# A change to a kernel

A Trainium2 kernel in Tile. Each change is traced through the code before it is run; then its result is given, and at the end why.

## The inputs

From the reference program:

~~~python
D_MODEL = 1024
BATCH = 1
SEQ = 256
DEPTH = 4
GRID_W = 64
CTX_LEN = 256
N_MIXERS = 4
BLOCK = 128
EPS = 1e-6
ROPE_BASE = 10000.0
ADALN_CHUNKS = 6
ATT_HEADS = 16
ATT_KV_HEADS = 4
ATT_GROUP = ATT_HEADS // ATT_KV_HEADS
ATT_HEAD_DIM = D_MODEL // ATT_HEADS
ATT_IN_DIM = (ATT_HEADS + 2 * ATT_KV_HEADS) * ATT_HEAD_DIM
WINDOW = 128
SSM_D_INNER = 2 * D_MODEL
SSM_HEAD_DIM = 64
SSM_HEADS = SSM_D_INNER // SSM_HEAD_DIM
SSM_GROUPS = 4
SSM_HPG = SSM_HEADS // SSM_GROUPS
SSM_STATE = 128
SSM_CONV = 5
SSM_CONV_DIM = SSM_D_INNER + 2 * SSM_GROUPS * SSM_STATE
SSM_IN_DIM = SSM_D_INNER + SSM_CONV_DIM + 2 * SSM_HEADS
ML_HEADS = 8
ML_QK_DIM = D_MODEL // (2 * ML_HEADS)
ML_V_DIM = D_MODEL // ML_HEADS
ML_IN_DIM = 2 * ML_HEADS * ML_QK_DIM + 2 * ML_HEADS * ML_V_DIM + 4 * ML_HEADS
MLA_HEADS = 16
MLA_Q_RANK = D_MODEL // 4
MLA_KV_RANK = D_MODEL // 4
MLA_NOPE = 64
MLA_ROPE = 32
MLA_V = 64
MLA_IN_DIM = MLA_Q_RANK + MLA_KV_RANK + MLA_ROPE
MOE_GROUPS = 4
~~~

The reference program's inputs, by name, type and shape:

~~~text
x: float32 [1, 256, 1024]
c: float32 [1, 1024]
ctx: float32 [1, 256, 1024]
c_ctx: float32 [1024]
norm1_g: float32 [4, 1024]
norm2_g: float32 [4, 1024]
w_mod: float32 [4, 1024, 6144]
b_mod: float32 [4, 6144]
moe_w_group: float32 [4, 1024, 4]
moe_b_group: float32 [4, 4]
moe_w_expert: float32 [4, 1024, 16]
moe_b_expert: float32 [4, 16]
moe_w_gate: float32 [4, 16, 1024, 256]
moe_w_up: float32 [4, 16, 1024, 256]
moe_w_down: float32 [4, 16, 256, 1024]
attn_w_in: float32 [1, 1024, 1536]
attn_sink: float32 [1, 16]
attn_w_out: float32 [1, 1024, 1024]
ssm_w_in: float32 [1, 1024, 5184]
ssm_conv_w: float32 [1, 5, 3072]
ssm_conv_b: float32 [1, 3072]
ssm_dt_bias: float32 [1, 2, 32]
ssm_a_log: float32 [1, 2, 32]
ssm_d: float32 [1, 2, 32]
ssm_norm_g: float32 [1, 2048]
ssm_w_out: float32 [1, 2048, 1024]
mlstm_w_in: float32 [1, 1024, 3104]
mlstm_gate_b: float32 [1, 4, 8]
mlstm_norm_g: float32 [1, 1024]
mlstm_w_out: float32 [1, 1024, 1024]
mla_w_in: float32 [1, 1024, 544]
mla_q_norm_g: float32 [1, 256]
mla_w_q_up: float32 [1, 256, 1536]
mla_kv_norm_g: float32 [1, 256]
mla_w_kv_up: float32 [1, 256, 2048]
mla_w_out: float32 [1, 1024, 1024]
final_norm_g: float32 [1024]
~~~

## The kernel

This version passes the check below. Parts that the changes do not touch are left out, as marked.

~~~python
from collections import deque
from contextlib import ExitStack
import concourse.bass as bass
import concourse.tile as tile
from concourse import mybir
F32 = mybir.dt.float32
F32R = mybir.dt.float32r
BF = mybir.dt.bfloat16
I32 = mybir.dt.int32
AF = mybir.ActivationFunctionType
OP = mybir.AluOpType
AX = mybir.AxisListType
PSUM = bass.MemoryType.PSUM
DRAM = bass.MemoryType.DRAM
D = 1024
EPS = 1e-6
NEG = -1.0e30
TINY = 1.0e-37
class Trunk:
    def __init__(self, ctx, tc, I, K, out, slots=128, opts=None):
        self.ctx, self.tc, self.nc, self.I, self.K, self.out = ctx, tc, tc.nc, I, K, out
        self.o = dict(ring=4, wl=9, manual=False, stop=None)
        self.o.update(opts or {})
        self.C = slots
        self.fq = deque()
    def setup(self):
        ctx, tc, nc, o = self.ctx, self.tc, self.nc, self.o
        self.const = ctx.enter_context(tc.tile_pool(name="const", bufs=1))
        self.S = ctx.enter_context(tc.tile_pool(name="small", bufs=4))
        self.H = ctx.enter_context(tc.tile_pool(name="stream", bufs=1))
        self.P = ctx.enter_context(tc.tile_pool(name="psum", bufs=1, space=PSUM))
        self.DR = ctx.enter_context(tc.tile_pool(name="dram", bufs=1, space=DRAM))
        if o["manual"]:
            ctx.enter_context(tc.manual_schedule())
        I, K = self.I, self.K
        self.X = [self.const.tile([128, D], F32, name=f"x{t}") for t in range(4)]
        cc = self.const.tile([128, 2, 8], F32, name="cc")
# ... lines 38 to 40 left out
        ij = self.const.tile([128, 128], F32, name="vrows", bufs=2)
        nc.gpsimd.iota(ij, pattern=[[1, 128]], base=0, channel_multiplier=-1,
                       allow_small_or_imprecise_dtypes=True)
        def mask(op, dt, name):
            m = self.const.tile([128, 128], dt, name=name)
            nc.vector.tensor_scalar(m, ij, 0.0, None, op0=op)
            return m
# ... lines 48 to 52 left out
        self.onesb = self.const.tile([128, 128], BF, name="onesb")
        nc.vector.memset(self.onesb, 1.0)
        self.onesf = self.const.tile([128, 128], F32, name="onesf")
        nc.vector.memset(self.onesf, 1.0)
        self.mhalf = self.const.tile([128, 1], F32, name="mhalf")
        nc.gpsimd.memset(self.mhalf, -0.5)
        self.mjle = self.const.tile([128, 128], BF, name="mjle")
        nc.vector.tensor_scalar(self.mjle, ij, 0.0, NEG, op0=OP.is_gt, op1=OP.mult)
        self.mjge = self.const.tile([128, 128], BF, name="mjge")
        nc.vector.tensor_scalar(self.mjge, ij, 0.0, NEG, op0=OP.is_lt, op1=OP.mult)
        th = self.const.tile([128, 2, 8], F32, name="cth")
        nc.scalar.activation(th, cc, AF.Tanh, scale=0.5)
        nc.vector.tensor_scalar(th, th, 0.5, 0.5, op0=OP.mult, op1=OP.add)
        self.cs = self.const.tile([128, 8, 32], F32, name="cs")
# ... lines 67 to 69 left out
        self.slot = self.const.tile([128, 128], BF, name="slot")
        nc.gpsimd.iota(self.slot, pattern=[[1, 128]], base=0, channel_multiplier=0,
                       allow_small_or_imprecise_dtypes=True)
        self.thr = self.const.tile([128, 4, 4], F32, name="thr")
# ... lines 74 to 76 left out
        self.tokv = self.const.tile([128, 4, 2, 3], BF, name="tokv")
# ... lines 78 to 81 left out
        self.odd = self.const.tile([128, 8, 2], F32, name="odd")
        nc.gpsimd.iota(self.odd, pattern=[[0, 8], [64, 2]], base=0, channel_multiplier=0,
                       allow_small_or_imprecise_dtypes=True)
        self.rb = self.const.tile([128, 4, 20], F32, name="rb")
        nc.gpsimd.dma_start(self.rb[:, :, 0:4], I["moe_b_group"].unsqueeze(0).to_broadcast([128, 4, 4]))
        nc.gpsimd.dma_start(self.rb[:, :, 4:20], I["moe_b_expert"].unsqueeze(0).to_broadcast([128, 4, 16]))
        self.flag = self.const.tile([128, 1], F32, name="flag")
        nc.vector.memset(self.flag, float(self.o.get("force", 0)))
        gr = self.const.tile([128, 128], F32, name="vrows", bufs=2)[:32]
        nc.scalar.dma_start(gr, I["norm1_g"].rearrange("i (j p) -> (i j) p", p=128))
        ps = self.P.tile([128, 512], F32, name="tr", bufs=2)
        nc.tensor.transpose(ps[:, :32], gr, self.ident[:32, :32])
        self.n1 = self.const.tile([128, 4, 8], F32, name="n1")
        nc.vector.tensor_copy(self.n1, ps[:, :32].rearrange("p (i j) -> p i j", j=8))
    def vectors(self):
# ... lines 97 to 99 left out
        T = lambda nm, shape: self.const.tile(shape, F32, name=nm)
        self.cw, self.ng, self.dsk = T("cw", [128, 144]), T("ng", [128, 16]), T("dskip", [128, 16])
        r0, r1 = (self.const.tile([128, 128], F32, name="vrows", bufs=2)[:n] for n in (120, 44))
# ... lines 103 to 135 left out
    def load_x(self):
        for t in range(4):
            src = self.I["ctx"] if t < 2 else self.I["x"]
            self.nc.scalar.dma_start(self.X[t], src[0, (t % 2) * 128:(t % 2 + 1) * 128, :])
    def wload(self, src, shape):
        t = self.H.tile([128, 2048], F32, name="w", bufs=self.o["ring"])
        n = 1
        for s in shape[1:]:
            n *= s
        v = t[:, :n]
        if len(shape) == 3:
            v = v.rearrange("p (a b) -> p a b", b=shape[2])
        self.nc.sync.dma_start(v, src)
        return v
    def pool(self, name, side="left"):
        return self.tc.tile_pool(name=name, bufs=1, reuse_waits="tile", side=side)
    def acc(self):
        return self.P.tile([128, 512], F32, name="acc", bufs=3)
    def tr(self):
        return self.P.tile([128, 512], F32, name="tr", bufs=2)
    def core(self):
        return self.P.tile([128, 512], F32, name="core", bufs=2)
    def split(self, pool, w, shape, name="split", bufs=3):
        hi = pool.tile(shape, F32R, name=name + "_hi", bufs=bufs)
        lo = pool.tile(shape, F32R, name=name + "_lo", bufs=bufs)
        self.nc.scalar.activation(hi, w, AF.Copy)
        self.nc.vector.tensor_sub(lo, w, hi)
        return hi, lo
    def mm3(self, ps, a, b, start, stop):
        mm = self.nc.tensor.matmul
        mm(ps, a[0], b[0], start=start, stop=False)
        mm(ps, a[0], b[1], start=False, stop=False)
        mm(ps, a[1], b[0], start=False, stop=stop)
    def mod_round(self, i, r):
        nc, I = self.nc, self.I
        st = {}
        def step(j):
            if j == 0:
                st["ps"] = self.P.tile([128, 512], F32, name="wm", bufs=1)
                st["b"] = (self.const if r == 2 else self.lay).tile([128, 512], F32, name=f"mod{r}", bufs=1)
# ... lines 176 to 186 left out
        def fin():
            m = st["b"]
            nc.vector.tensor_add(m, st["ps"], m)
            if r == 0:
# ... lines 191 to 193 left out
                A = self.S.tile([128, 2, 8], F32, name="A1", bufs=2)
                B = self.S.tile([128, 2, 8], F32, name="B1", bufs=2)
# ... lines 196 to 204 left out
            if r == 2:
                n2 = self.lay.tile([128, 512], F32, name="mod0")[:64]
# ... lines 207 to 210 left out
            lat = (self.const if r == 2 else self.lay).tile([128, 512], F32, name=f"lat{r}", bufs=1)
# ... lines 212 to 216 left out
    def mod_rows(self, pool, name, r, k):
        rows = []
        for s in range(2):
            d = pool.tile([128, D], F32, name=f"{name}{s}")
            for h in range(2):
                g = 32 * (2 * k + h)
                self.nc.gpsimd.partition_broadcast(d[:, h * 512:(h + 1) * 512], self.mod[r][s][g:g + 1, :])
            rows.append(d)
        return rows
    def fill(self, n=1):
        for _ in range(n):
            if self.fq:
                self.fq.popleft()()
    def drain(self):
        while self.fq:
            self.fq.popleft()()
    def rstd(self, x, junk, n=D):
        nc = self.nc
        ss = self.S.tile([128, 1], F32, name="ss")
        nc.scalar.activation(junk, x, AF.Square, accum_out=ss)
        v = self.S.tile([128, 1], F32, name="var")
        nc.vector.tensor_scalar(v, ss, 1.0 / n, EPS, op0=OP.mult, op1=OP.add)
        r = self.S.tile([128, 1], F32, name="rstd")
        self.last_pow = nc.gpsimd.tensor_tensor(r, v, self.mhalf, op=OP.pow)
        return r
    def norm1(self, pool, hpool=None):
        nc = self.nc
        hpool = hpool or pool
        self.hhi = [hpool.tile([128, 2, 512], F32R, name=f"hhi{q}") for q in range(4)]
        self.hlo = [hpool.tile([128, 2, 512], F32R, name=f"hlo{q}") for q in range(4)]
        for t in range(4):
            s = t // 2
            xn = pool.tile([128, D], F32, name="xn", bufs=2)
            r = self.rstd(self.X[t], xn)
            nc.vector.tensor_scalar(xn, self.X[t], r, None, op0=OP.mult)
            for h in range(2):
# ... lines 253 to 256 left out
                hf = pool.tile([128, 4, 128], F32, name="hf", bufs=2)
# ... lines 258 to 273 left out
    def h(self, j, c0=0, c1=512):
        return self.hhi[j // 2][:, j % 2, c0:c1], self.hlo[j // 2][:, j % 2, c0:c1]
    def wcols(self, w, c0, n, k0=0, kn=8):
        return [self.wload(w[(k0 + q) * 128:(k0 + q + 4) * 128, c0:c0 + n].rearrange("(j p) n -> p j n", p=128),
                           [128, 4, n]) for q in range(0, kn, 4)]
    def blk(self, pool, tiles, c, n=256, **kw):
        r = []
        for v in tiles:
            hi, lo = self.split(pool, v[:, :, c:c + n], [128, 4, n], **kw)
            r += [(hi[:, j, :], lo[:, j, :]) for j in range(4)]
        return r
    def blocks(self, pool, w, c0, n, k0=0, kn=8, **kw):
        for a in range(0, n, 512):
            m = min(512, n - a)
            tiles = self.wcols(w, c0 + a, m, k0, kn)
            for b in range(0, m, 256):
                yield (a + b) // 256, self.blk(pool, tiles, b, **kw)
    def rows_proj(self, ps, W, t):
        for j in range(8):
            self.mm3(ps, self.h(j, t * 128, (t + 1) * 128), W[j], j == 0, j == 7)
    def residual(self, pool, ps, t, c0, scale=None, last=False, bufs=2):
        nc = self.nc
        tmp = pool.tile([128, 512], F32, name="restmp", bufs=bufs)
        g = self.g1[t // 2][:, c0:c0 + 512]
        if scale is None:
            nc.vector.tensor_mul(tmp, ps, g)
        else:
            nc.vector.scalar_tensor_tensor(tmp, ps, scale, g, op0=OP.mult, op1=OP.mult)
        x = self.X[t][:, c0:c0 + 512]
        (nc.vector if last else nc.gpsimd).tensor_add(x, x, tmp)
    def out_proj(self, pool, w, lhs, tiles, k0=0, nk=8, scale=None, name="wo", bufs=5, kc=2, rb=2):
        nc = self.nc
        for nb in range(2):
            W = []
            for v in self.wcols(w, nb * 512, 512, k0, nk):
                for q in range(0, 4, kc):
                    hi, lo = (pool.tile([128, kc, 512], F32R, name=name + n, bufs=bufs) for n in "hl")
# ... lines 311 to 318 left out
    def route(self, pool, keep, i, tiles, C, dense=False):
        nc, I, T = self.nc, self.I, len(tiles)
        n = T * 128
        wr = pool.tile([128, 8, 96], F32, name="wr")
# ... lines 323 to 325 left out
        hd = None if dense else self.DR.tile([n, D], F32, name=f"hd{i}")
        hT = []
        pr = self.core()
        for ti, t in enumerate(tiles):
            s = t // 2
            h2 = pool.tile([128, D], F32, name="h2", bufs=4)
# ... lines 332 to 336 left out
            hT.append(pool.tile([128, 8, 128], F32, name="h2T", bufs=4 if dense else 2))
# ... lines 338 to 348 left out
        S = lambda nm, shape, dt=F32: pool.tile([128, *shape], dt, name=nm)
# ... lines 350 to 352 left out
        def ranks(v, m, nm):
            d = S(nm + "d", [m, 4, 4])
            nc.vector.tensor_tensor(d, v.unsqueeze(2).to_broadcast([128, m, 4, 4]),
                                    v.unsqueeze(3).to_broadcast([128, m, 4, 4]), op=OP.subtract)
            nc.vector.tensor_tensor(d, d, self.thr.unsqueeze(1).to_broadcast([128, m, 4, 4]), op=OP.is_ge)
            r = S(nm + "r", [m, 4])
            nc.vector.tensor_reduce(r, d, axis=AX.X, op=OP.add)
            return r
        G = lg[:, :, 0:4]
# ... lines 362 to 374 left out
        def weights():
# ... lines 376 to 381 left out
            v = S("pickv", [T, 2, 16])
            nc.vector.tensor_mul(v, a12, lg[:, :, 4:20].unsqueeze(2).to_broadcast([128, T, 2, 16]))
            m = S("pickm", [T, 2])
            nc.vector.tensor_reduce(m, v, axis=AX.X, op=OP.add)
            w = keep.tile([128, 2, T], F32, name="pickw")
            self.w1, self.w2 = w[:, 0, :], w[:, 1, :]
            nc.vector.tensor_sub(self.w2, m[:, :, 1], m[:, :, 0])
            nc.scalar.activation(self.w2, self.w2, AF.Exp)
            nc.vector.scalar_tensor_tensor(den, self.w2, 1.0, den, op0=OP.add, op1=OP.mult)
            nc.vector.reciprocal(self.w1, den)
            nc.vector.tensor_mul(self.w2, self.w2, self.w1)
        if dense:
# ... lines 394 to 396 left out
            for k, w in enumerate((self.w1, self.w2)):
                nc.vector.tensor_mul(a12[:, :, k, :], a12[:, :, k, :], w.unsqueeze(2).to_broadcast([128, T, 16]))
            nc.vector.tensor_add(self.comb, a12[:, :, 0, :], a12[:, :, 1, :])
            return
# ... lines 401 to 408 left out
        U = 16 // par
        ev = S("ev", [T * 2, U, 3], BF)
        au = a12.rearrange("p t k e -> p (t k) e")
        if par == 2:
            av = S("av", [T * 2, U])
            nc.vector.tensor_reduce(av, au.rearrange("p t (u q) -> p t u q", q=2), axis=AX.X, op=OP.add)
            au = av
        nc.vector.tensor_mul(ev, au.unsqueeze(3).to_broadcast([128, T * 2, U, 3]),
                             self.tokv[:, :T].rearrange("p t k c -> p (t k) c").unsqueeze(2).to_broadcast([128, T * 2, U, 3]))
        place = pp[:, :16 * T].rearrange("p (t e) -> p t e", e=16)
        if par == 2:
            far = S("far", [T, 16])
            nc.vector.tensor_scalar(far, place, float(C), 200.0, op0=OP.is_ge, op1=OP.mult)
            nc.vector.tensor_add(far, far, self.odd.rearrange("p a b -> p (a b)").unsqueeze(1).to_broadcast([128, T, 16]))
            nc.vector.tensor_add(far, far, place)
            place = far
        pk = S("pk", [T, 2, 16])
        nc.vector.tensor_mul(pk, a12, place.unsqueeze(2).to_broadcast([128, T, 2, 16]))
        ps = S("ps", [T * 2])
        nc.vector.tensor_reduce(ps, pk.rearrange("p t k e -> p (t k) e"), axis=AX.X, op=OP.add)
        oh = S("oh", [T * 2, 128], BF)
        for q in range(0, T * 2, 4):
            nc.vector.tensor_tensor(oh[:, q:q + 4], self.slot.unsqueeze(1).to_broadcast([128, 4, 128]),
                                    ps[:, q:q + 4].unsqueeze(2).to_broadcast([128, 4, 128]), op=OP.is_equal)
        pl = self.core()
        for q in range(T * 2):
# ... lines 435 to 440 left out
        self.gi, self.si = (keep.tile([128, U], I32, name=k) for k in ("gi", "si"))
# ... lines 442 to 450 left out
    def experts_dense(self, pool, i, tiles):
        nc, I = self.nc, self.I
        acc = [pool.tile([128, D], F32, name=f"dacc{ti}") for ti in range(len(tiles))]
# ... lines 454 to 477 left out
    def gated(self, pool, pg):
        nc = self.nc
        a = pool.tile([128, 256], F32, name="act", bufs=2)
        nc.scalar.activation(a, pg[:, :256], AF.Tanh, scale=0.5)
        nc.vector.scalar_tensor_tensor(a, a, 1.0, pg[:, :256], op0=OP.add, op1=OP.mult)
        nc.vector.scalar_tensor_tensor(a, a, 0.5, pg[:, 256:], op0=OP.mult, op1=OP.mult)
        return a
    def act_T(self, pool, a, split=False):
# ... lines 486 to 490 left out
        if split:
            ah, al = (pool.tile([128, 2, 128], F32R, name="actT" + k, bufs=2) for k in "hl")
# ... lines 493 to 495 left out
        aT = pool.tile([128, 2, 128], F32, name="actT", bufs=2)
        nc.scalar.activation(aT, v, AF.Copy)
        return aT
    def eload(self, src):
        pool, name, bufs = self.rings[self.ne % len(self.rings)]
        self.ne += 1
        t = pool.tile([128, 2048], F32, name=name, bufs=bufs)
        self.nc.sync.dma_start(t, src)
        return t
    def expert_weights(self, i, e):
        I = self.I
        return (self.eload(I["moe_w_gate"][i, e].rearrange("(p j) f -> p (j f)", j=8)),
                self.eload(I["moe_w_up"][i, e].rearrange("(p j) f -> p (j f)", j=8)),
                self.eload(I["moe_w_down"][i, e].rearrange("(p j) d -> p (j d)", j=2)))
    def experts(self, pool, i, tiles, C, yd):
# ... lines 511 to 513 left out
        xgs = [pool.tile([128, D], F32, name=f"xg{k}") for k in range(2)]
# ... lines 515 to 517 left out
        def lo_part(lo, v, hi):
            cnt[0] += 1
            (nc.gpsimd if cnt[0] % 4 == 0 else nc.vector).tensor_sub(lo, v, hi)
        def chunk(parts):
            hi = pool.tile([128, 2, 512], F32R, name="ehi", bufs=4)
            lo = pool.tile([128, 2, 512], F32R, name="elo", bufs=4)
            for k, v in enumerate(parts):
                nc.scalar.activation(hi[:, k, :], v, AF.Copy)
                lo_part(lo[:, k, :], v, hi[:, k, :])
            return hi, lo
        def fetch(u):
# ... lines 529 to 532 left out
            if par == 1:
                x = [pool.tile([128, 8, 128], F32R, name="xT" + k, bufs=2) for k in "hl"]
            else:
                x = pool.tile([128, 8, 128], F32, name="xT", bufs=2)
# ... lines 537 to 567 left out
        def down(u, wd, a):
# ... lines 569 to 582 left out
            y = pool.tile([128, D], F32, name="y", bufs=2)
# ... lines 584 to 588 left out
        U = 16 // par
# ... lines 590 to 597 left out
    def combine(self, yd, tiles):
        nc = self.nc
        for ti, t in enumerate(tiles):
            y = self.wload(yd[ti * 256:(ti + 1) * 256, :].rearrange("(p k) d -> p k d", k=2), [128, 2, D])
            ya, yb = y[:, 0, :], y[:, 1, :]
            nc.scalar.activation(ya, ya, AF.Copy, scale=self.w1[:, ti:ti + 1])
            nc.vector.scalar_tensor_tensor(ya, yb, self.w2[:, ti:ti + 1], ya, op0=OP.mult, op1=OP.add)
            nc.vector.tensor_mul(ya, ya, self.g2[t // 2])
            x = self.X[t]
            nc.gpsimd.tensor_add(x[:, :384], x[:, :384], ya[:, :384])
            nc.vector.tensor_add(x[:, 384:], x[:, 384:], ya[:, 384:])
    def attn(self):
        nc, I, K = self.nc, self.I, self.K
        w_in = I["attn_w_in"][0]
        with ExitStack() as right, ExitStack() as left:
            pa = right.enter_context(self.pool("a_core", "right"))
            kz = [pa.tile([128, 2, 512], F32, name=f"kz{a}") for a in range(2)]
            vr = pa.tile([128, 4, 256], F32, name="vr")
            qT = [[pa.tile([128, 2, 512], F32, name=f"qT{a}{g}") for g in range(2)] for a in range(2)]
# ... lines 617 to 631 left out
    def attn_proj(self, pool, w_in, kz, vr, qT):
        nc, I, K = self.nc, self.I, self.K
        cosd = pool.tile([128, 2, 64], F32, name="cosd")
        sind = pool.tile([128, 2, 64], F32, name="sind")
        nc.gpsimd.dma_start(cosd, K["rope64_cos"].rearrange("(t p) d -> p t d", p=128))
        nc.gpsimd.dma_start(sind, K["rope64_sin"].rearrange("(t p) d -> p t d", p=128))
        def rope(dst, src, t, nh):
            if t < 2:
                nc.scalar.activation(dst, src, AF.Copy)
                return
            c = cosd[:, t - 2, :].unsqueeze(1).to_broadcast([128, nh, 64])
            m = pool.tile([128, nh, 64], F32, name="ropetmp", bufs=2)
            nc.vector.tensor_mul(m, src, c)
            for h in range(2):
                sn = sind[:, t - 2, h * 32:(h + 1) * 32].unsqueeze(1).to_broadcast([128, nh, 32])
                nc.vector.tensor_mul(dst[:, :, h * 32:(h + 1) * 32], src[:, :, (1 - h) * 32:(2 - h) * 32], sn)
            nc.vector.tensor_add(dst, dst, m)
        self.norm1(pool)
        heads = lambda v: v.rearrange("p (h d) -> p h d", d=64)
        for nb, W in self.blocks(pool, w_in, D, 512):
            for t in range(4):
# ... lines 653 to 658 left out
                kr = pool.tile([128, 256], F32, name="kr", bufs=2)
# ... lines 660 to 668 left out
        for kv, W in self.blocks(pool, w_in, 0, D):
            if kv % 2 == 0:
                qrs = [pool.tile([128, 4, 2, 64], F32, name=f"qr{t}") for t in range(4)]
# ... lines 672 to 690 left out
    def attn_core(self, pool, pout, kz, vr, qT):
        nc, I = self.nc, self.I
        sink = pool.tile([128, 16], F32, name="sink")
        nc.gpsimd.dma_start(sink, I["attn_sink"][0:1, :].to_broadcast([128, 16]))
        nsink = pool.tile([128, 16], F32, name="nsink")
        nc.vector.tensor_scalar(nsink, sink, -1.0, None, op0=OP.mult)
        ohi = [pout.tile([128, 2, 512], F32R, name=f"ohi{v}") for v in range(4)]
        olo = [pout.tile([128, 2, 512], F32R, name=f"olo{v}") for v in range(4)]
        for t in range(4):
            nk = 2 if t < 2 else 4
            tok = slice(t * 128, (t + 1) * 128)
            for kv in range(4):
                PT = [pool.tile([128, 2, 4, 128], F32, name="PT", bufs=4) for _ in range(nk // 2)]
                nm = pool.tile([128, 4], F32, name="nm", bufs=3)
                sm = pool.tile([128, 4], F32, name="sm", bufs=3)
                es = pool.tile([128, 4], F32, name="es", bufs=3)
                pr = []
                for g in range(4):
# ... lines 709 to 716 left out
                    mx = self.S.tile([128, 1], F32, name="mx")
                    nc.vector.tensor_reduce(mx, ps[:, :nk * 128], axis=AX.X, op=OP.max)
                    nc.vector.tensor_scalar(nm[:, g:g + 1], mx, -0.125, nsink[:, hd:hd + 1], op0=OP.mult, op1=OP.min)
                    p = pool.tile([128, 512], F32, name="p", bufs=8)
                    nc.scalar.activation(p[:, :nk * 128], ps[:, :nk * 128], AF.Exp, bias=nm[:, g:g + 1], scale=0.125,
                                         accum_out=sm[:, g:g + 1])
                    pr.append(p)
                nc.vector.tensor_add(es, nm, sink[:, 4 * kv:4 * kv + 4])
                nc.scalar.activation(es, es, AF.Exp)
                nc.vector.tensor_add(sm, sm, es)
                nc.vector.reciprocal(sm, sm)
# ... lines 728 to 750 left out
    def ssm(self):
        with self.pool("s_h") as ph:
            with self.pool("s_pre") as pool:
                self.norm1(pool, ph)
                self.ssm_gates(pool, ph)
            with self.pool("s_late") as pl, self.pool("s_mid") as pm, self.pool("s_main") as pool:
                self.ssm_main(pool, pl, pm)
    def split8(self, pool, tiles, cols, m, name, bufs):
        hi = pool.tile([128, 8, m], F32R, name=name + "_hi", bufs=bufs)
        lo = pool.tile([128, 8, m], F32R, name=name + "_lo", bufs=bufs)
        for q, v in enumerate(tiles):
            k = slice(4 * q, 4 * q + 4)
            self.nc.scalar.activation(hi[:, k, :], v[:, :, cols], AF.Copy)
            self.nc.vector.tensor_sub(lo[:, k, :], v[:, :, cols], hi[:, k, :])
        return hi, lo
    def cols_proj(self, ps, W):
        for j in range(8):
            self.mm3(ps, (W[0][:, j, :], W[1][:, j, :]), self.h(j), j == 0, j == 7)
    def log1p_exp_neg_abs(self, pool, x, name):
        nc = self.nc
        n, m = x.shape
        e = pool.tile([n, m], F32, name=name + "e")
        u = pool.tile([n, m], F32, name=name + "u")
        nc.scalar.activation(e, x, AF.Abs)
        nc.scalar.activation(e, e, AF.Exp, scale=-1.0)
        nc.vector.tensor_scalar(u, e, 1.0, None, op0=OP.add)
        nc.vector.scalar_tensor_tensor(e, u, -1.0, e, op0=OP.add, op1=OP.subtract)
        nc.scalar.activation(u, u, AF.Ln)
        nc.vector.tensor_sub(u, u, e)
        return u
    def ssm_gates(self, pool, keep):
# ... lines 782 to 784 left out
        W = self.split8(pool, tiles, slice(0, 64), 64, "wdt", 1)
# ... lines 786 to 788 left out
        x = pool.tile([64, 512], F32, name="dtx")
# ... lines 790 to 793 left out
        T = lambda nm, p=keep: p.tile([128, 4, 64], F32, name=nm)
        self.dt, self.ac, self.ddt, self.etot = T("dt_row"), T("ac_row"), T("ddt"), T("etot")
        a_row = T("a_row", pool)
        for src, dst in ((x, self.dt), (lg, a_row)):
# ... lines 798 to 805 left out
        for d in range(2):
            nc.vector.tensor_copy(self.ac[:, :, 32 * d:32 * d + 32],
                                  p2[:, d * 128:(d + 1) * 128].rearrange("p (c h) -> p c h", c=4))
        tot = p2[:, 256:512].rearrange("p (c h) -> p c h", c=4)
        nc.vector.tensor_sub(self.ddt, tot, self.ac)
        nc.scalar.activation(self.ddt, self.ddt, AF.Exp)
        nc.vector.tensor_mul(self.ddt, self.ddt, self.dt)
        nc.scalar.activation(self.etot, tot, AF.Exp)
        p2 = self.tr()
        for c in range(4):
            nc.tensor.transpose(p2[:64, c * 128:(c + 1) * 128], self.ac[:, c, :], self.ident)
        acT = pool.tile([64, 512], F32, name="acT")
        nc.vector.tensor_copy(acT, p2[:64, :])
        self.acd = self.DR.tile([64, 512], F32, name="acd")
        nc.gpsimd.dma_start(self.acd, acT)
    def conv_silu(self, pool, ps, f, out):
        nc = self.nc
        y = pool.tile([128, 512], F32, name="cy", bufs=2)
# ... lines 824 to 833 left out
    def wpair(self, c0, c1):
        w_in = self.I["ssm_w_in"][0]
        t = self.H.tile([128, 2048], F32, name="w", bufs=self.o["ring"]).rearrange("p (j n) -> p j n", n=128)
        for k, c in enumerate((c0, c1)):
            self.nc.sync.dma_start(t[:, 8 * k:8 * k + 8, :], w_in[:, c:c + 128].rearrange("(j p) n -> p j n", p=128))
        return t
    def cols128(self, pool, ps, t, k):
        for q in range(2):
            hi, lo = (pool.tile([128, 4, 128], F32R, name="wc" + n, bufs=4) for n in "hl")
            v = t[:, 8 * k + 4 * q:8 * k + 4 * q + 4, :]
            self.nc.scalar.activation(hi, v, AF.Copy)
            self.nc.gpsimd.tensor_sub(lo, v, hi)
            for j in range(4):
                self.mm3(ps, (hi[:, j, :], lo[:, j, :]), self.h(4 * q + j), q == 0 and j == 0, q == 1 and j == 3)
    def ssm_main(self, pool, late, mid):
        nc = self.nc
        T = lambda nm, bufs=1, p=pool: p.tile([128, 512], F32, name=nm, bufs=bufs)
        tok = lambda c: slice(c * 128, (c + 1) * 128)
        seg = lambda v: v.rearrange("p (c l) -> p c l", c=4)
        def bc(g):
            BT, CT, Br = T("xs", 3), T("CT", 2), T("Br", 2)
            CB = [T("CBf", 2), T("CBb", 2)]
# ... lines 856 to 867 left out
            for d, m in ((0, self.ge), (1, self.le)):
                nc.vector.tensor_mul(seg(CB[d]), seg(p2), m.unsqueeze(1).to_broadcast([128, 4, 128]))
            return CT, Br, CB
        def px(ft):
            w = self.wpair(2048 + 128 * ft, 128 * ft)
            ps = self.acc()
            self.cols128(mid, ps, w, 0)
            xs = T("xs", 3)
            self.conv_silu(pool, ps, ft, xs)
            p2 = self.tr()
            for c in range(4):
                nc.tensor.transpose(p2[:, tok(c)], xs[:, tok(c)], self.ident)
            xr = T("xr", 2)
            nc.scalar.activation(xr, p2, AF.Copy)
            return w, xs, xr
        def head(ft, w, xs, xr, CT, Br, CB, gs, first):
            xv = xr.rearrange("p (c h e) -> p c h e", c=4, h=2)
            u, ud = [], []
            for d in range(2):
                hs = slice(32 * d + 2 * ft, 32 * d + 2 * ft + 2)
                for lst, src, nm in ((ud, self.ddt, "ud"), (u, self.dt, "u")):
                    v = T(nm, 2, late)
                    nc.vector.tensor_mul(v.rearrange("p (c h e) -> p c h e", c=4, h=2), xv,
                                         src[:, :, hs].unsqueeze(3).to_broadcast([128, 4, 2, 64]))
                    lst.append(v)
            M, CE = [], []
            for d in range(2):
                e = 32 * d + 2 * ft
                A = pool.tile([128, 2, 4, 128], F32, name="A", bufs=2)
                nc.gpsimd.dma_start(A.rearrange("p h c l -> p (h c l)"),
                                    self.acd[e:e + 2, :].rearrange("(o h) n -> o (h n)", o=1).to_broadcast([128, 1024]))
                m = pool.tile([128, 2, 4, 128], F32, name="M", bufs=2)
                for h in range(2):
                    for c in range(4):
                        nc.vector.tensor_scalar(m[:, h, c, :], A[:, h, c, :], self.ac[:, c, e + h:e + h + 1], 0.0,
                                                op0=OP.subtract, op1=OP.min)
                mf = m.rearrange("p h c l -> p (h c l)")
                nc.scalar.activation(mf, mf, AF.Exp)
                mh = m.rearrange("p h c l -> p h (c l)")
                nc.vector.tensor_mul(mh, mh, CB[d].unsqueeze(1).to_broadcast([128, 2, 512]))
                Af = A.rearrange("p h c l -> p (h c l)")
                nc.scalar.activation(Af, Af, AF.Exp)
                Ah = A.rearrange("p h c l -> p h (c l)")
                nc.gpsimd.tensor_mul(Ah, Ah, CT.unsqueeze(1).to_broadcast([128, 2, 512]))
                M.append(m)
                CE.append(A)
            st = {}
            for d, order in ((0, (0, 1, 2, 3)), (1, (1, 0, 3, 2))):
# ... lines 916 to 919 left out
                sv = late.tile([128, 3, 128], F32, name=f"st{d}")
# ... lines 921 to 932 left out
            zt = T("zt", 1, late)
            nc.scalar.activation(zt, ps, AF.Tanh, scale=0.5)
            nc.vector.scalar_tensor_tensor(zt, zt, 1.0, ps, op0=OP.add, op1=OP.mult)
            py = self.core()
# ... lines 937 to 951 left out
            hi, lo = (late.tile([128, 512], F32R, name=f"y{k}{ft % 4}") for k in "hl")
            ng = self.ng[:, ft:ft + 1]
            nc.scalar.activation(hi, y, AF.Copy, scale=ng)
            nc.vector.scalar_tensor_tensor(lo, y, ng, hi, op0=OP.mult, op1=OP.subtract)
            return hi, lo
        def out(g, gs, ys):
            pn = self.core()
            for t in range(4):
                nc.tensor.matmul(pn[:, t:t + 1], gs[:, tok(t)], self.onesf[:, 0:1], start=True, stop=True)
            rs = mid.tile([128, 4], F32, name="grstd", bufs=2)
            nc.vector.tensor_scalar(rs, pn[:, 0:4], 1.0 / 512, EPS, op0=OP.mult, op1=OP.add)
            nc.gpsimd.tensor_tensor(rs, rs, self.mhalf.to_broadcast([128, 4]), op=OP.pow)
            self.out_proj(mid, self.I["ssm_w_out"][0], lambda k, t: (ys[k][0][:, tok(t)], ys[k][1][:, tok(t)]), range(4),
                          k0=4 * g, nk=4, scale=lambda t: rs[:, t:t + 1], name="wc", bufs=4, kc=1, rb=1)
        grp = bc(0)
        cur = px(0)
# ... lines 968 to 977 left out
    def mlstm(self):
        with ExitStack() as left, ExitStack() as right:
            pq = left.enter_context(self.pool("m_qkv"))
            qT = [pq.tile([128, 512], F32, name=f"qT{a}") for a in range(4)]
            kT = [pq.tile([128, 512], F32, name=f"kT{a}") for a in range(4)]
            va = [pq.tile([128, 8, 130], F32, name=f"va{t}") for t in range(4)]
            gt = {}
            with self.pool("m_h") as ph:
# ... lines 986 to 989 left out
                og = [po.tile([128, D], F32, name=f"og{t}") for t in range(4)]
# ... lines 991 to 997 left out
    def mlstm_gates(self, pool, keep, gt):
# ... lines 999 to 1003 left out
        for k in range(2):
            wz = pool.tile([128, 8, 64], F32, name="wgz", bufs=2)
# ... lines 1006 to 1013 left out
            x = pool.tile([64, 512], F32, name=f"gx{k}")
# ... lines 1015 to 1017 left out
        lg = self.log1p_exp_neg_abs(pool, fg, "lf")
        nc.vector.scalar_tensor_tensor(fg, fg, 0.0, lg, op0=OP.min, op1=OP.subtract)
        zero = pool.tile([64, 128], F32, name="zero")
        nc.gpsimd.memset(zero, 0.0)
        bc = pool.tile([64, 512], F32, name="bcum")
        cm = pool.tile([64, 512], F32, name="cmax")
# ... lines 1024 to 1026 left out
        def fl(v, d):
            return v[:, ::-1] if d else v
# ... lines 1029 to 1035 left out
        mp = pool.tile([64, 4], F32, name="mprev")
        cl = pool.tile([64, 4], F32, name="clast")
# ... lines 1038 to 1050 left out
        self.cmd = self.DR.tile([2, 4, 8, 128], F32, name="cmd")
# ... lines 1052 to 1054 left out
        ws = pool.tile([64, 512], F32, name="ws")
        wi = pool.tile([64, 512], F32, name="wint")
        for v, col in ((ws, cl), (wi, mp)):
            v3, c3 = v.rearrange("p (c n) -> p c n", c=4), col.unsqueeze(2).to_broadcast([64, 4, 128])
            if v is ws:
                nc.vector.tensor_sub(v3, r.rearrange("p (c n) -> p c n", c=4), c3)
            else:
                nc.vector.tensor_sub(v3, c3, cm.rearrange("p (c n) -> p c n", c=4))
            nc.scalar.activation(v, v, AF.Exp)
        em = bc
        nc.vector.tensor_add(em, bc, cm)
        nc.scalar.activation(em, em, AF.Exp, scale=-1.0)
        cw = pool.tile([64, 4], F32, name="cw")
        nc.vector.tensor_sub(cw, mp, cl)
        nc.scalar.activation(cw, cw, AF.Exp)
        cwd = self.DR.tile([64, 4], F32, name="cwd")
        nc.gpsimd.dma_start(cwd, cw)
        gt["cw"] = keep.tile([128, 2, 4, 4], F32, name="cwb")
# ... lines 1073 to 1076 left out
        for nm, v in (("r", r), ("ws", ws), ("wi", wi), ("em", em)):
# ... lines 1078 to 1080 left out
            gt[nm] = keep.tile([128, 4, 2, 8], F32, name="g_" + nm)
            nc.vector.tensor_copy(gt[nm], p2[:, :256].rearrange("p (c d h) -> p c d h", c=4, d=2)[:, :, :, :8])
    def mlstm_proj(self, pool, qT, kT, va, og):
        nc, I = self.nc, self.I
        w_in = I["mlstm_w_in"][0]
        for c0, dst, sc in ((0, qT, 1.0), (512, kT, 0.125)):
            tiles = self.wcols(w_in, c0, 512)
            for a in range(4):
                W = self.split8(pool, tiles, slice(128 * a, 128 * a + 128), 128, "split", 3)
                ps = self.acc()
                self.cols_proj(ps, W)
                nc.scalar.activation(dst[a], ps, AF.Copy, scale=sc)
            self.fill(4)
        for t in range(4):
# ... lines 1095 to 1102 left out
        ngr = pool.tile([128, D], F32, name="ngr")
        nc.gpsimd.dma_start(ngr, I["mlstm_norm_g"].to_broadcast([128, D]))
        for nb, W in self.blocks(pool, w_in, 2048, 1024):
            k = slice(256 * nb, 256 * nb + 256)
            for t in range(4):
                ps = self.acc()
                self.rows_proj(ps[:, :256], W, t)
                nc.scalar.activation(og[t][:, k], ps[:, :256], AF.Tanh, scale=0.5)
                nc.vector.scalar_tensor_tensor(og[t][:, k], og[t][:, k], 1.0, ngr[:, k], op0=OP.add, op1=OP.mult)
            self.fill(2)
        self.drain()
    def mlstm_core(self, pool, qT, kT, va, og, gt):
# ... lines 1115 to 1118 left out
        for c in range(4):
# ... lines 1120 to 1122 left out
            for d in range(2):
                if (c, d) in ((3, 0), (2, 1)):
                    continue
                v = pool.tile([128, 512], F32, name="kw", bufs=6)
                nc.vector.tensor_mul(v.rearrange("p (h e) -> p h e", h=8), p2.rearrange("p (h e) -> p h e", h=8),
                                     gt["ws"][:, c, d, :].unsqueeze(2).to_broadcast([128, 8, 64]))
                kw[c, d] = v
        for d, order in ((0, (0, 1, 2, 3)), (1, (1, 0, 3, 2))):
            for n in range(3):
                c, nx = order[n], order[n + 1]
                s = pool.tile([128, 4, 130], F32, name=f"cst{d}{n}")
# ... lines 1134 to 1148 left out
        for c in range(4):
            qz = pool.tile([128, 8, 128], F32, name="qz", bufs=2)
# ... lines 1151 to 1155 left out
            SD = []
            for d in range(2):
                m = pool.tile([128, 8, 128], F32, name="SD", bufs=3)
                nc.gpsimd.dma_start(m.rearrange("p h n -> p (h n)"),
                                    self.cmd[d, c].rearrange("(o h) n -> o (h n)", o=1).to_broadcast([128, D]))
                nc.vector.tensor_sub(m, gt["r"][:, c, d, :].unsqueeze(2).to_broadcast([128, 8, 128]), m)
                nc.vector.tensor_scalar(m, m, 0.0, None, op0=OP.min)
                nc.scalar.activation(m, m, AF.Exp)
                nc.vector.tensor_mul(m, m, (self.ge, self.le)[d].unsqueeze(1).to_broadcast([128, 8, 128]))
                SD.append(m)
            for q in range(2):
# ... lines 1167 to 1174 left out
            hs = pool.tile([128, D], F32, name="hs", bufs=2)
            for hd in range(8):
# ... lines 1177 to 1185 left out
                for d in range(2):
                    o = slice(d * 130, d * 130 + 130)
                    num = pool.tile([128, 130], F32, name="num", bufs=4)
                    if (c, d) in st:
                        nc.scalar.activation(num, pi[:, o], AF.Copy, scale=gt["wi"][:, c, d, hd:hd + 1])
                        nc.vector.tensor_add(num, num, pn[:, o])
                    else:
                        nc.scalar.activation(num, pn[:, o], AF.Copy)
                    den = self.S.tile([128, 1], F32, name="mden")
# ... lines 1195 to 1202 left out
            sq = pool.tile([128, D], F32, name="hsq")
            ss = pool.tile([128, 8], F32, name="hss", bufs=2)
# ... lines 1205 to 1209 left out
            nc.vector.scalar_tensor_tensor(og[c].rearrange("p (h e) -> p h e", h=8),
                                           og[c].rearrange("p (h e) -> p h e", h=8), 0.5,
                                           ss.unsqueeze(2).to_broadcast([128, 8, 128]), op0=OP.mult, op1=OP.mult)
    def rows_T(self, pool, x, t, hi, lo, n=8):
        nc = self.nc
        for q in range(0, n, 4):
            ps = self.tr()
            for j in range(4):
                nc.tensor.transpose(ps[:, j * 128:(j + 1) * 128], x[:, (q + j) * 128:(q + j + 1) * 128], self.ident)
            for u in range(2):
                v = ps[:, u * 256:(u + 1) * 256].rearrange("p (j k) -> p j k", j=2)
                a, b = (m[q // 2 + u][:, :, t * 128:(t + 1) * 128] for m in (hi, lo))
                nc.scalar.activation(a, v, AF.Copy)
                nc.vector.tensor_sub(b, v, a)
    def mlstm_out(self, pool, og):
        yh, yl = ([pool.tile([128, 2, 512], F32R, name=f"m{k}{q}") for q in range(4)] for k in "hl")
        for t in range(4):
            self.rows_T(pool, og[t], t, yh, yl)
        sl = lambda m, k, t: m[k // 2][:, k % 2, t * 128:(t + 1) * 128]
        self.out_proj(pool, self.I["mlstm_w_out"][0], lambda k, t: (sl(yh, k, t), sl(yl, k, t)), range(4))
    def mla(self):
        with ExitStack() as right, ExitStack() as left:
            with self.pool("l_lat") as pz:
                cq = [pz.tile([128, 2, 256], F32R, name="cq" + k) for k in "hl"]
                ckv = [pz.tile([128, 2, 512], F32R, name="ckv" + k) for k in "hl"]
                krT = pz.tile([128, 512], F32, name="krT")
# ... lines 1236 to 1239 left out
                kT = [pa.tile([128, 2, 512], F32, name=f"kT{a}") for a in range(8)]
                vr = [pa.tile([128, D], F32, name=f"vr{t}") for t in range(4)]
                qT = [pa.tile([128, 4, 256], F32, name=f"qT{q}") for q in range(4)]
# ... lines 1243 to 1245 left out
            o = [[po.tile([128, 2, 256], F32R, name=f"o{k}{q}") for q in range(4)] for k in "hl"]
# ... lines 1247 to 1253 left out
    def rope32(self, pool, x, t, rp, n):
        nc = self.nc
        co, si = (v[:, t - 2, :].unsqueeze(1).to_broadcast([128, n, 32]) for v in rp)
        a = pool.tile([128, 16, 32], F32, name="ropea")[:, :n]
        b = pool.tile([128, 16, 32], F32, name="ropeb")[:, :n]
        nc.vector.tensor_mul(a, x, co)
        for h in range(2):
            k, o = slice(16 * h, 16 * h + 16), slice(16 - 16 * h, 32 - 16 * h)
            nc.vector.tensor_mul(b[:, :, k], x[:, :, o], si[:, :, k])
        nc.vector.tensor_add(x, a, b)
    def mla_down(self, pool, cq, ckv, krT, rp):
# ... lines 1265 to 1268 left out
        kr = [pool.tile([128, 96], F32, name=f"krow{t}") for t in range(4)]
        def lat(ps, t0, t, g0, dst):
            x = pool.tile([128, 256], F32, name="lrow", bufs=2)
# ... lines 1272 to 1276 left out
            f = pool.tile([128, 2, 128], F32, name="lrowT", bufs=2)
            for j in range(2):
                nc.scalar.activation(f[:, j, :], p2[:, j * 128:(j + 1) * 128], AF.Copy, scale=gn[:, g0 + j:g0 + j + 1])
            a, b = (m[:, :, t0 * 128:(t0 + 1) * 128] for m in dst)
            nc.scalar.activation(a, f, AF.Copy)
            nc.vector.tensor_sub(b, f, a)
        W = []
        for j0, n in ((0, 6), (6, 2)):
            v = self.wload(w_in[j0 * 128:(j0 + n) * 128, 256:544].rearrange("(j p) n -> p j n", p=128), [128, n, 288])
            for q in range(0, n, 3):
                m = min(3, n - q)
                hi, lo = self.split(pool, v[:, q:q + m, :], [128, m, 288], name="lkv")
                W += [(hi[:, j, :], lo[:, j, :]) for j in range(m)]
        for t in range(4):
# ... lines 1291 to 1295 left out
            if t >= 2:
                self.rope32(pool, kr[t][:, 64:96].unsqueeze(1), t, rp, 1)
        p2 = self.tr()
        for t in range(4):
# ... lines 1300 to 1308 left out
    def mla_up(self, pool, cq, ckv, krT, rp, kT, vr, qT):
# ... lines 1310 to 1312 left out
        qr = [pool.tile([128, 16, 96], F32, name=f"qrow{t}") for t in range(2)]
# ... lines 1314 to 1331 left out
        for nb in range(4):
# ... lines 1333 to 1335 left out
            for a in range(2):
# ... lines 1337 to 1343 left out
                nc.vector.tensor_copy(d[0:64, 1, :], ps[64:128, :])
                nc.vector.tensor_copy(d[64:96, :, :], krT[64:96, :].unsqueeze(1).to_broadcast([32, 2, 512]))
            for t in range(4):
                ps = self.acc()
# ... lines 1348 to 1352 left out
    def mla_core(self, pool, kT, vr, qT, ohi, olo):
        nc, I = self.nc, self.I
        sc = 96.0 ** -0.5
        for a in range(8):
            po = self.core()
            PT = []
            for h in range(2):
                hd = 2 * a + h
                pt = pool.tile([128, 4, 2, 128], F32, name="PT", bufs=4)
                for t in range(2):
# ... lines 1363 to 1365 left out
                    mx = self.S.tile([128, 1], F32, name="mx")
                    nc.vector.tensor_reduce(mx, ps, axis=AX.X, op=OP.max)
                    nc.vector.tensor_scalar(mx, mx, -sc, None, op0=OP.mult)
                    sm = self.S.tile([128, 1], F32, name="lsum")
                    p = pool.tile([128, 512], F32, name="p", bufs=6)
                    nc.scalar.activation(p, ps, AF.Exp, bias=mx, scale=sc, accum_out=sm)
                    nc.vector.reciprocal(sm, sm)
                    nc.vector.tensor_scalar(p, p, sm, None, op0=OP.mult)
# ... lines 1374 to 1391 left out
    def final(self):
        nc = self.nc
        with self.pool("final") as pool:
            g = pool.tile([128, D], F32, name="fg")
            nc.gpsimd.dma_start(g, self.I["final_norm_g"].rearrange("(o n) -> o n", o=1).to_broadcast([128, D]))
            for t in (2, 3):
                y = pool.tile([128, D], F32, name="fy", bufs=2)
                r = self.rstd(self.X[t], y)
                nc.vector.scalar_tensor_tensor(y, self.X[t], r, g, op0=OP.mult, op1=OP.mult)
                nc.sync.dma_start(self.out[0, (t - 2) * 128:(t - 1) * 128, :], y)
    def run(self):
        self.setup()
        if self.o.get("first"):
            self.vectors()
        if self.layers():
            return
        fi = self.const.tile([128, 1], I32, name="flagi")
        self.nc.vector.tensor_copy(fi, self.flag)
        over = self.nc.values_load(fi[0:1, 0:1])
        with self.tc.If(over > 0):
            self.load_x()
            self.layers(dense=True)
    def layers(self, dense=False):
        first, stop = self.o.get("first", 0), self.o["stop"]
        mixers = [self.attn, self.ssm, self.mlstm, self.mla]
        for i in range(first, 4):
            self.layer, self.mod = i, {}
            with self.pool("layer") as self.lay:
# ... lines 1420 to 1430 left out
                R = keep.enter_context(self.pool("moe", "right"))
# ... lines 1432 to 1440 left out
            else:
                yd = self.DR.tile([256 * len(tiles), D], F32, name=f"yd{i}")
# ... lines 1443 to 1456 left out
    def dump(self):
        for t in range(4):
            self.nc.sync.dma_start(self.out[t * 128:(t + 1) * 128, :], self.X[t])
        return True
def constants():
    import numpy as np
    c = {}
    for n, rot in (("rope64", 64), ("rope32", 32)):
        row = np.repeat(np.arange(4), 64).astype(np.float32)
        col = np.tile(np.arange(64), 4).astype(np.float32)
# ... lines 1467 to 1473 left out
_INS = ['x', 'c', 'ctx', 'c_ctx', 'norm1_g', 'norm2_g', 'w_mod', 'b_mod', 'moe_w_group', 'moe_b_group',
# ... lines 1475 to 1478 left out
def kernel(**inputs):
# ... lines 1480 to 1484 left out
    for name in _INS:
        a = _np.ascontiguousarray(inputs[name])
        arrays[f"in_{name}_dram"] = a
        I[name] = nc.dram_tensor(f"in_{name}_dram", a.shape, mybir.dt.from_np(a.dtype), kind="ExternalInput").ap()
    for name, a in constants().items():
        arrays[f"const_{name}_dram"] = a
        K[name] = nc.dram_tensor(f"const_{name}_dram", a.shape, F32, kind="ExternalInput").ap()
    out = nc.dram_tensor("out_0_dram", (1, 256, D), F32, kind="ExternalOutput").ap()
# ... lines 1493 to 1498 left out
~~~

## The check

Each version is built for the chip and then run in the instruction-level simulator with its race detector on. The run must end, and the outputs must be finite and agree with the reference within bounds. A version can fail by a data race, a semaphore race, a deadlock, NaN or inf, wrong values, a read of memory that it has not written, or a refusal by the build. The simulator fills memory that was never written with NaN and refuses most reads of bytes that still belong to an earlier tile. Tile gives a tile its slot at its first write; tiles of one tag take their slots in the order in which the code first writes them, while other ready work may be reordered; a deadlock over slots is found when the kernel is built.

## Change 1, to the kernel above

~~~diff
--- before.py
+++ after.py
@@ -897,12 +897,11 @@
                 nc.gpsimd.dma_start(A.rearrange("p h c l -> p (h c l)"),
                                     self.acd[e:e + 2, :].rearrange("(o h) n -> o (h n)", o=1).to_broadcast([128, 1024]))
                 m = pool.tile([128, 2, 4, 128], F32, name="M", bufs=2)
-                for h in range(2):
-                    for c in range(4):
-                        nc.vector.tensor_scalar(m[:, h, c, :], A[:, h, c, :], self.ac[:, c, e + h:e + h + 1], 0.0,
-                                                op0=OP.subtract, op1=OP.min)
+                acs = self.ac[:, :, e:e + 2].rearrange("p c h -> p h c").unsqueeze(3).to_broadcast([128, 2, 4, 128])
+                nc.vector.tensor_sub(m, A, acs)
                 mf = m.rearrange("p h c l -> p (h c l)")
-                nc.scalar.activation(mf, mf, AF.Exp)
+                nc.scalar.activation(mf, mf, AF.Abs)
+                nc.scalar.activation(mf, mf, AF.Exp, scale=-1.0)
                 mh = m.rearrange("p h c l -> p h (c l)")
                 nc.vector.tensor_mul(mh, mh, CB[d].unsqueeze(1).to_broadcast([128, 2, 512]))
                 Af = A.rearrange("p h c l -> p (h c l)")
~~~

### Trace

1. The diff has two hunks, both in `head`.
 - Eight `tensor_scalar` calls per direction, writing `m[:, h, c, :]` from `A[:, h, c, :]` and the scalar `self.ac[:, c, e + h:e + h + 1]` (subtract, then min 0), become one `tensor_sub(m, A, acs)`. `acs` is a permuted, broadcast view of `self.ac`.
 - One Exp on `mf` becomes Abs in place, then Exp with scale -1.0.
 - No tile, tag, bufs, PSUM bank or DMA changes.

2. Index of the view. `T` in `ssm_gates` makes `self.ac` [128, 4, 64], so a partition row is 256 floats with c step 64 and head step 1. `self.ac[:, :, e:e + 2]` is [128, 4, 2]. The rearrange "p c h -> p h c" gives [128, 2, 4] with steps 1 and 64, and `unsqueeze(3)` plus broadcast adds step 0, count 128.
 - First trip, d=0, ft=0, e=0: (h=0, c=0) reads offset 0 and (h=1, c=3) reads 3*64+1=193. The old form read `self.ac[:, 3, 1:2]`, also 193.
 - Middle, d=1, ft=0, e=32: (h=1, c=2) reads 128+33=161, and the old form matches.
 - Last, d=1, ft=15, e=62: (h=1, c=3) reads 192+63=255, the last element. In bounds.

3. Does `A` have the same order? Its DMA fills (h c l) from rows e and e+1 of `self.acd`, which is [64, 512]. `acT` was transposed from `self.ac[:, c, :]` into columns c*128 onwards, so a row is (c l). `A[:, h, c, l]` is therefore ac at token l of chunk c for head e+h. The view pairs with it at the same h and c, constant over l.

4. Are the operands legal? `m` and `A` are [128, 2, 4, 128] F32, and `acs` has the same shape with three free dims. The Trainium skill's page on DVE scalar operands and state gives the tensor-tensor layout three 3-D patterns. Free dims 2, 4, 128 with steps 1, 64, 0 fit, even if nothing merges. `ranks` already sends [128, m, 4, 4] broadcast operands, three free dims, through `tensor_tensor`. All three operands lie in SBUF, and the partition stays dim 0. Both inputs are 128-partition tiles starting at partition 0, one quadrant, so the two-input hang condition is not met.

5. Is exp(-|x|) the same function as exp(min(x, 0))? With x = A - ac they agree for x ≤ 0. For x > 0 the old value is 1 and the new one is exp(-x). The question is whether any x > 0 survives the CB multiply.
 - d=0: `ij` is l - p and `CB[0]` is masked by `self.ge`. That mask's definition is left out, but its name and `mask(op, ...)` point to l ≥ p. If ac is a forward cumulative sum of non-positive terms, l=100, p=20 gives ac[100] ≤ ac[20], so x ≤ 0.
 - d=1: `self.le` keeps l ≤ p. A reverse cumulative sum at l=20 contains the terms of p=100 and more, so again x ≤ 0.

6. The sign and cumulative lines in `ssm_gates` are left out. Printed evidence: `self.ddt` is Exp of `tot - self.ac` with no clamp, and `etot` is Exp of `tot`. `Af` is Exp of raw `A`, likewise without a clamp. These are decay factors, which matches non-positive steps. If kept entries were materially positive, the old min would have flattened real decays to 1 and the passing result would already be off. Rounding could leave x near +1e-5 on an equal pair, where old gives 1 and new gives 0.99999. On the diagonal, both operands come from the same ac value through a transpose, so x is about 0 and the result about 1.

7. Do masked entries stay finite? There x > 0, so exp(-x) lies in (0, 1] or underflows to 0. Multiplied by the zero of CB it is 0. Without the Abs and the scale -1.0, exp(x) could overflow and meet 0 as NaN. The Abs comes before the Exp on `mf`, which takes scale -1.0, and that shuts that path.

8. Who writes each byte first? The sub covers 2*4*128=1024 elements of `m`, the whole tile, before Abs reads it. `mf` is a view of `m`, and both activations run elementwise in place. No reduced precision is involved.

9. Orders. DMA of `A` to sub, sub to Abs, Abs to Exp, Exp to mask multiply are all accesses to tracked tiles, so waits are generated. The removed calls took with them only waits on the same `A`, `m` and `self.ac`; the single sub carries those. The later in-place Exp of `Af` must wait for the sub's read of `A`, a tracked write-after-read. The M and A tags still have bufs=2 with two allocations per `head` and the same first-write sequence, so no new slot cycle arises.

10. Abs on ScalarE is already used in `log1p_exp_neg_abs`, followed there by the same Exp with scale -1.0. The skill's ScalarE page lists abs as filler in every table set, so Exp's set serves both.

11. Weighing: no certain fault appears. The riskiest new access is the permuted broadcast `acs`, closed by the offset match in step 2 and the three-free-dim count. The riskiest new arithmetic is the fold of positive x, closed by `nc.vector.tensor_mul(mh, mh, CB[d]...)`, with residual doubt from the unseen sign lines. The forecast is a pass.

Verdict before the run: it passes the check (chance of passing: 93 in 100).

### Result

The version passed the check.

## Why change 1 passed

A near version produced NaN or inf:

~~~text
NonfiniteError: dt.float32@M_5512_set:[[1024, 128], [1, 1024]]_acted has 25725 nonfinite elements, 19.626617431640625%
~~~

From that version to this one:

~~~diff
--- before.py
+++ after.py
@@ -901,8 +901,8 @@
                 nc.vector.tensor_sub(m, A, acs)
                 mf = m.rearrange("p h c l -> p (h c l)")
-                nc.scalar.activation(mf, mf, AF.Exp)
+                nc.scalar.activation(mf, mf, AF.Abs)
+                nc.scalar.activation(mf, mf, AF.Exp, scale=-1.0)
                 mh = m.rearrange("p h c l -> p h (c l)")
-                nc.vector.scalar_tensor_tensor(mh, mh, 1.0, CB[d].unsqueeze(1).to_broadcast([128, 2, 512]),
-                                               op0=OP.min, op1=OP.mult)
+                nc.vector.tensor_mul(mh, mh, CB[d].unsqueeze(1).to_broadcast([128, 2, 512]))
                 Af = A.rearrange("p h c l -> p (h c l)")
                 nc.scalar.activation(Af, Af, AF.Exp)
~~~

The easiest place to break is the decay tile `m`. The new `nc.vector.tensor_sub(m, A, acs)` no longer carries `op1=OP.min` against 0.0, so masked pairs keep large positive differences. `nc.scalar.activation(mf, mf, AF.Abs)` followed by `AF.Exp, scale=-1.0` bounds every exponential by 1. Where the difference is at most 0 this is the old function. Where it is positive, exp(-x) replaces 1, and the `CB[d]` multiply removes it on the masked pairs, because `bc` multiplies CB by `self.ge` or `self.le`.

The near version applied `AF.Exp` directly to the difference and clamped afterwards with `1.0, CB[d]...` and `op0=OP.min`. Its message names a tile M, viewed as 128 by 1024, with 25725 nonfinite elements. Of 131072 elements that is 19.6266 percent, as printed. The suffix `_acted` points to the activation's output, and the code agrees. Of the three writes to `m` there, the sub takes a difference of two values of the same cumulative array and the last one caps its factor at 1.0. Only the Exp of a large positive difference overflows to inf, before the min could act. The deciding rule comes from the message: a nonfinite intermediate is refused, even if a later instruction would clamp it. Whether the near version's final output would have been finite is not run.

`acs` pairs each (h, c) with the same scalar as before.

On a chip. No chip run of this version is shown, and a pass in the simulator leaves that open.

The trace in hindsight. Step 7 decided it: Abs, then Exp with scale -1.0, keeps the masked side finite. Step 2 closes the indexing; its offsets 193, 161 and 255 recount correctly.

Step 1 is false in "The diff has two hunks": the diff has one hunk, holding two edits.

Step 7 feared NaN from inf times zero. As arithmetic that would hold for this version's plain multiply if the Abs and the scale -1.0 were missing, but the check would stop such a version earlier, at the inf in M, as it stopped the near version.

Step 5 rested on left-out mask definitions and step 6 on left-out sign lines. The passing comparison supports both for the inputs checked: no change to a kept pair moves the outputs beyond the bounds. It also settles the three-free-dim broadcast operand for the build and simulator.

To carry over. When a clamp before an Exp is removed or moved after it, check that the exponent is still bounded on the entries a later mask discards, since the check refuses an intermediate inf. Then check that the replacement equals the old function wherever the mask keeps the entry.
